# A change to a kernel

A Trainium2 kernel in Tile for eight cores. Each change is traced through the code before it is run; then its result is given, and at the end why.

## The inputs

From the reference program:

~~~python
D_MODEL = 1024
BATCH = 1
SEQ = 1024
DEPTH = 1
CHUNK = 64
MIX_W = D_MODEL
FOX_W = MIX_W // 2
LRU_W = MIX_W - FOX_W
FOX_HEADS = 8
FOX_HD = FOX_W // FOX_HEADS
LRU_BLOCKS = 8
LRU_BW = LRU_W // LRU_BLOCKS
LRU_C = 8.0
CONV_K = 4
D_FF = 4 * D_MODEL
Q_BLOCK = 128
LN_EPS = 1e-5
DN_ALPHA = (2.0 * DEPTH) ** 0.25
DN_BETA = (8.0 * DEPTH) ** -0.25
Q_OFF = 0
K_OFF = Q_OFF + FOX_W
V_OFF = K_OFF + FOX_W
LX_OFF = V_OFF + FOX_W
LG_OFF = LX_OFF + LRU_W
FG_OFF = LG_OFF + LRU_W
IN_COLS = FG_OFF + FOX_HEADS
kernel_name = "fox_rglru_macaron_deepnorm_block"
_drawn_inputs = setup_float32
def setup_float32(seed: int = 0) -> dict:
    key = jax.random.key(0)
    ks = iter(jax.random.split(key, 32))
    f32 = jnp.float32
    def nrm(shape, scale):
        return jax.random.normal(next(ks), shape, f32) * scale
    d_in, d_ff = D_MODEL ** -0.5, D_FF ** -0.5
    x = jax.random.normal(next(ks), (BATCH, SEQ, D_MODEL), f32)
    w_in = nrm((DEPTH, D_MODEL, IN_COLS), d_in)
    w_in = w_in.at[:, :, V_OFF:V_OFF + FOX_W].multiply(DN_BETA)
    a0 = jax.random.uniform(next(ks), (DEPTH, LRU_W), f32, 0.9, 0.999)
    p = a0 ** (1.0 / LRU_C)
    lru_lambda = jnp.log(p) - jnp.log1p(-p)
    return {
        "x": x,
        "ffn1_w_gate": nrm((DEPTH, D_MODEL, D_FF), d_in),
        "ffn1_w_up": nrm((DEPTH, D_MODEL, D_FF), d_in),
        "ffn1_w_down": nrm((DEPTH, D_FF, D_MODEL), d_ff * DN_BETA),
        "ln1_g": 1.0 + nrm((DEPTH, D_MODEL), 0.02),
        "ln1_b": nrm((DEPTH, D_MODEL), 0.02),
        "w_in": w_in,
        "b_forget": 3.0 + nrm((DEPTH, FOX_HEADS), 0.1),
        "conv_w": nrm((DEPTH, CONV_K, LRU_W), CONV_K ** -0.5),
        "conv_b": nrm((DEPTH, LRU_W), 0.02),
        "rg_wa": nrm((DEPTH, LRU_BLOCKS, LRU_BW, LRU_BW), LRU_BW ** -0.5),
        "rg_ba": nrm((DEPTH, LRU_BLOCKS, LRU_BW), 0.02),
        "rg_wx": nrm((DEPTH, LRU_BLOCKS, LRU_BW, LRU_BW), LRU_BW ** -0.5),
        "rg_bx": nrm((DEPTH, LRU_BLOCKS, LRU_BW), 0.02),
        "lru_lambda": lru_lambda,
        "w_out": nrm((DEPTH, MIX_W, D_MODEL), (MIX_W ** -0.5) * DN_BETA),
        "ln2_g": 1.0 + nrm((DEPTH, D_MODEL), 0.02),
        "ln2_b": nrm((DEPTH, D_MODEL), 0.02),
        "ffn2_w_gate": nrm((DEPTH, D_MODEL, D_FF), d_in),
        "ffn2_w_up": nrm((DEPTH, D_MODEL, D_FF), d_in),
        "ffn2_w_down": nrm((DEPTH, D_FF, D_MODEL), d_ff * DN_BETA),
        "ln3_g": 1.0 + nrm((DEPTH, D_MODEL), 0.02),
        "ln3_b": nrm((DEPTH, D_MODEL), 0.02),
    }
def setup_float32(seed=0):
    import zlib
    import numpy as np
    out = dict(_drawn_inputs(seed))
    spreads = {}
    factors = {'ln1_g': 2.671,
     'b_forget': 64.0,
     'rg_ba': 30.05,
     'rg_bx': 28.697,
     'ln2_g': 2.831,
     'ln2_b': 2.847,
     'ln3_g': 7.538,
     'ln3_b': 7.769}
    for name, (base, spread) in spreads.items():
        noise = np.random.default_rng([zlib.crc32(name.encode()), seed]).standard_normal(out[name].shape)
        drawn = base * np.exp(spread * noise) if base else spread * noise
        out[name] = __import__('jax').numpy.asarray(drawn.astype(out[name].dtype))
    for name, factor in factors.items():
        out[name] = (out[name] * factor).astype(out[name].dtype)
    return out
def setup_inputs():
    return {k: jnp.asarray(v).astype(jnp.bfloat16) for k, v in setup_float32(0).items()}
~~~

## The kernel

This version passes the check below.

~~~python
from concourse import mybir, bass, libnrt
import concourse.tile as tile
from concourse.kernels.custom_comms.operand import DstId, remote_transfer
BF = mybir.dt.bfloat16
F32 = mybir.dt.float32
AF = mybir.ActivationFunctionType
ALU = mybir.AluOpType
AX = mybir.AxisListType
POOL = mybir.EngineType.Pool
SYNC = mybir.DependencyInfo(mybir.DependencyClass.Sync, mybir.DependencyReason.DATA)
ALPHA = 2.0 ** 0.25
EPS = 1e-5
NEG = -1e30
SLOT = 322
def input_shard_spec():
    head = ("hbm", "core_a", "core_b")
    return {
        "ffn1_w_gate": (None, None, "hbm"),
        "ffn1_w_up": (None, None, "hbm"),
        "ffn1_w_down": (None, "hbm", None),
        "ffn2_w_gate": (None, None, "hbm"),
        "ffn2_w_up": (None, None, "hbm"),
        "ffn2_w_down": (None, "hbm", None),
        "b_forget": (None, "hbm"),
        "conv_w": (None, None, head),
        "conv_b": (None, head),
        "rg_wa": (None, head, None, None),
        "rg_ba": (None, head, None),
        "rg_wx": (None, head, None, None),
        "rg_bx": (None, head, None),
        "lru_lambda": (None, head),
    }
def core_of(arm, rank):
    dst = arm.logical - arm.logical % 8 + rank
    ph = libnrt.logical_to_physical_core_id(dst, node_id_4=arm.node_id_4, trn_type="TRN2")
    pa = libnrt.PhysicalAddress.from_phys(ph, node_id=arm.node_id_4)
    return pa, libnrt.get_dma_mask_from_physical(int(arm) % 128, ph)
def engines_from(arm, rank):
    src = arm.logical - arm.logical % 8 + rank
    ph = libnrt.logical_to_physical_core_id(src, node_id_4=arm.node_id_4, trn_type="TRN2")
    return bin(libnrt.get_dma_mask_from_physical(ph, int(arm) % 128)).count("1")
def pair_send(tc, cc, sem, dst, src):
    for arm in tc.SwitchCoreId([POOL], n=128):
        pa, mask = core_of(arm, (arm.logical % 8) ^ 1)
        cc.remote_dma(dst, src, remote_sem=sem, pid=pa.pnc, routing_id=pa.rid, dma_engine_mask=mask)
    cc.wait_inc(sem, 16, acquire=[dst])
def group_send(tc, cc, sem, dst, src):
    for arm in tc.SwitchCoreId([POOL], n=128):
        me = arm.logical % 8
        a, h = me >> 1, me & 1
        dests = []
        for b in range(4):
            pa, mask = core_of(arm, 2 * b + h)
            dests.append((bin(mask).count("1"), b, pa, mask))
        dests.sort(key=lambda t: (t[0], t[1]))
        used, transfers = 0, []
        for _, b, pa, mask in dests:
            take = 0
            for e in range(16):
                if mask >> e & 1 and not used >> e & 1 and bin(take).count("1") < 4:
                    take |= 1 << e
            assert bin(take).count("1") == 4
            used |= take
            transfers.append(
                remote_transfer(
                    dst_ids=[DstId(rid=pa.rid, pnc=pa.pnc)],
                    dma_engine_mask=take,
                    remote_sem=sem.sem,
                    src=src[:, b, :],
                    dst=dst[:, a, :],
                )
            )
        cc.remote_dma_fused(transfers)
    cc.wait_inc(sem, 16, acquire=[dst])
def kernel(tc, ins, outs):
    nc = tc.nc
    V, S, G, T = nc.vector, nc.scalar, nc.gpsimd, nc.tensor
    with (
        tc.sbuf_pool(name="const", bufs=1) as cp,
        tc.sbuf_pool(name="wts", bufs=13) as wp,
        tc.sbuf_pool(name="keep", bufs=1) as kp,
        tc.sbuf_pool(name="tmp", bufs=1) as tp,
        tc.psum_pool(name="pf", bufs=3) as pf,
        tc.psum_pool(name="py", bufs=2) as py,
        tc.psum_pool(name="pm", bufs=3) as pm,
    ):
        queue = []
        def load(out, in_, paced=True):
            ins = nc.sync.dma_start(out=out, in_=in_)
            if paced and len(queue) > 1:
                tc.add_manual_dep(ins.ins, queue[-2].ins.name, SYNC, reason="few loads ahead of an exchange")
            queue.append(ins)
        def load_gate_up(n):
            gu = []
            for c in range(4):
                pair = []
                for nm in ("gate", "up"):
                    d = ins[f"ffn{n}_w_{nm}"][0].rearrange("(k p) c -> p k c", p=128)
                    pair.append((wp.tile([128, 8, 512], BF, name=f"w{nm}{n}{c}", tag="w"), d))
                for lo in (0, 256):
                    for t, d in pair:
                        for k in (0, 4) if n == 2 else (0,):
                            e = k + 4 if n == 2 else 8
                            load(t[:, k:e, lo : lo + 256], d[:, k:e, c * 512 + lo : c * 512 + lo + 256], n == 2)
                        if n == 1 and not pids:
                            pids.append(nc.sync.partition_id())
                            load_x(0)
                if n == 1 and c == 0:
                    load_x(1)
                gu.append([t for t, _ in pair])
            return gu
        def load_down(n):
            d = ins[f"ffn{n}_w_down"][0].rearrange("(k p) c -> p k c", p=128)
            dn = []
            for col in range(2):
                for kh in range(2):
                    t = wp.tile([128, 8, 512], BF, name=f"wd{n}{col}{kh}", tag="w")
                    step = 2 if n == 2 else 4
                    for lo in range(0, 8, step):
                        load(t[:, lo : lo + step, :],
                             d[:, 8 * kh + lo : 8 * kh + lo + step, col * 512 : (col + 1) * 512], n == 2 or col > 0)
                    dn.append(t)
            return dn
        xs, pids = [], []
        def load_x(half):
            xr = kp.tile([128, 1024], BF, name=f"x{half}", tag=f"x{half}")
            load(xr[:], ins["x"][0][bass.ds((pids[0] // 2) * 128 + 512 * half, 128), :], False)
            xs.append(xr)
        loading = tc.manual_schedule(engines={mybir.EngineType.SP})
        loading.__enter__()
        w1 = (load_gate_up(1), load_down(1))
        wi = [wp.tile([128, 8, 2, 256], BF, name=f"wi{p}", tag="w") for p in range(2)]
        wv = cp.tile([128, 8, 260], BF, name="wv")
        w_in = ins["w_in"][0].rearrange("(k p) c -> p k c", p=128)
        hs = pids[0] % 2
        for k in (0, 4):
            load(wv[:, k : k + 4, 0:256], w_in[:, k : k + 4, bass.ds(hs * 256 + 1024, 256)])
        load(wv[:, :, 256:260], w_in[:, :, bass.ds(hs * 4 + 2560, 4)])
        for j, off in enumerate((0, 512, 1536, 2048)):
            for k in (0, 4):
                load(wi[j // 2][:, k : k + 4, j % 2, :], w_in[:, k : k + 4, bass.ds(hs * 256 + off, 256)])
        lnrow = {}
        def norm_rows(i):
            for c in "gb":
                nm = f"ln{i}_{c}"
                lnrow[nm] = cp.tile([128, 1024], BF, name=f"row_{nm}", tag=f"row{i % 2}{c}")
                load(lnrow[nm][:], ins[nm][0:1, :].to_broadcast([128, 1024]))
        norm_rows(1)
        wo = wp.tile([128, 4, 1024], BF, name="wo", tag="w")
        w_out = ins["w_out"][0]
        for lo, off in ((0, 0), (64, 512)):
            for c in (0, 512):
                load(wo[lo : lo + 64, :, c : c + 512],
                     w_out[bass.ds(hs * 256 + off, 256), c : c + 512].rearrange("(s p) c -> p s c", p=64))
        norm_rows(2)
        w2 = (load_gate_up(2), load_down(2))
        loading.__exit__(None, None, None)
        warm = cp.tile([128, 128], BF, name="warm")
        V.memset(warm[:], 0.0)
        ident = cp.tile([128, 128], BF, name="ident")
        nident = cp.tile([128, 128], BF, name="nident")
        maskq = cp.tile([128, 128], BF, name="maskq")
        maskk = cp.tile([128, 128], BF, name="maskk")
        tri = cp.tile([128, 128], F32, name="tri")
        last = cp.tile([128, 128], F32, name="last")
        hident = cp.tile([128, 128], BF, name="hident")
        for t, val in ((ident, 1.0), (nident, -1.0), (hident, 0.5)):
            V.memset(t[:], val)
            G.affine_select(out=t[:], in_=t[:], pattern=[[-1, 128]], compare_op=ALU.is_equal,
                            fill=0.0, base=0, channel_multiplier=1)
        V.memset(maskq[:], 0.0)
        G.affine_select(out=maskq[:], in_=maskq[:], pattern=[[-1, 128]], compare_op=ALU.is_ge,
                        fill=NEG, base=0, channel_multiplier=1)
        V.memset(maskk[:], 0.0)
        G.affine_select(out=maskk[:], in_=maskk[:], pattern=[[1, 128]], compare_op=ALU.is_ge,
                        fill=NEG, base=0, channel_multiplier=-1)
        V.memset(tri[:], -1.0)
        G.affine_select(out=tri[:], in_=tri[:], pattern=[[1, 128]], compare_op=ALU.is_ge,
                        fill=0.0, base=0, channel_multiplier=-1)
        V.memset(last[:], 1.0)
        G.affine_select(out=last[:], in_=last[:], pattern=[[0, 128]], compare_op=ALU.is_ge,
                        fill=0.0, base=-127, channel_multiplier=1)
        vec = cp.tile([40, 128], BF, name="vec")
        V.memset(vec[:], 0.0)
        for i, nm in enumerate(("ln1_g", "ln1_b", "ln2_g", "ln2_b")):
            nc.gpsimd.dma_start(out=vec[8 * i : 8 * i + 8, :], in_=ins[nm][0].rearrange("(k p) -> k p", p=128))
        for lo in (0, 64):
            nc.gpsimd.dma_start(out=vec[32:36, lo : lo + 64], in_=ins["conv_w"][0])
            nc.gpsimd.dma_start(out=vec[36:37, lo : lo + 64], in_=ins["conv_b"][:, :])
            nc.gpsimd.dma_start(out=vec[38:39, lo : lo + 64], in_=ins["lru_lambda"][:, :])
        nc.gpsimd.dma_start(out=vec[37:38, 0:64], in_=ins["rg_ba"][0])
        nc.gpsimd.dma_start(out=vec[37:38, 64:128], in_=ins["rg_bx"][0])
        wax = cp.tile([128, 128], BF, name="wax")
        nc.gpsimd.dma_start(out=wax[64:128, 0:64], in_=ins["rg_wa"][0, 0])
        nc.gpsimd.dma_start(out=wax[64:128, 64:128], in_=ins["rg_wx"][0, 0])
        bfor = cp.tile([128, 4], BF, name="bfor")
        nc.gpsimd.dma_start(out=bfor[:], in_=ins["b_forget"][0:1, :].to_broadcast([128, 4]))
        vecT = cp.tile([128, 40], F32, name="vecT")
        taps = cp.tile([128, 4, 64], BF, name="taps")
        hbias = cp.tile([128, 1], F32, name="hbias")
        csp = cp.tile([128, 2], F32, name="csp")
        lng = {1: vecT[:, 0:8], 2: vecT[:, 16:24]}
        lnb = {1: vecT[:, 8:16], 2: vecT[:, 24:32]}
        def vectors():
            vps = pm.tile([128, 40], BF, name="vps", tag="m")
            T.transpose(vps[:, :], vec[:, :], ident[0:40, 0:40])
            V.tensor_copy(vecT[:], vps[:, :])
            V.tensor_scalar(out=hbias[:], in0=vecT[:, 37:38], scalar1=0.5, scalar2=0.0, op0=ALU.mult, op1=ALU.add)
            S.activation(out=csp[:, 0:1], in_=vecT[:, 38:39], func=AF.Softplus, scale=-1.0)
            table(AF.Tanh)
            for i, m in ((1, -8.0), (0, -4.0)):
                V.tensor_scalar(out=csp[:, i : i + 1], in0=csp[:, 0:1], scalar1=m, scalar2=0.0,
                                op0=ALU.mult, op1=ALU.add)
            for i in range(4):
                V.tensor_scalar(out=taps[64:128, i, :], in0=ident[64:128, 64:128],
                                scalar1=vecT[64:128, 32 + i : 33 + i], scalar2=0.0, op0=ALU.mult, op1=ALU.add)
        def two(shape, dt, name):
            return [kp.tile(shape, dt, name=f"{name}{i}") for i in range(2)]
        rf1, rwo = (two([128, 1024], BF, n) for n in ("rf1", "rwo"))
        rf2 = rf1
        rz = two([128, 4, SLOT], BF, "rz")
        rc = two([128, 4, 2], BF, "rc")
        rm = two([128, 4, 128], BF, "rm")
        ka = kp.tile([128, 1024], BF, name="ka")
        qa = two([128, 512], BF, "qa")
        V.memset(ka[64:128, :], 0.0)
        V.memset(ka[96:97, :], 1.0)
        for t in qa:
            V.memset(t[64:128, :], 0.0)
            V.memset(t[64:67, :], 1.0)
        lxp = kp.tile([128, 3 + 1024], BF, name="lxp")
        V.memset(lxp[64:128, 0:3], 0.0)
        carry = two([128, 5], F32, "carry")
        V.memset(carry[0][:, 0:1], 0.0)
        hcarry = two([128, 1], F32, "hcarry")
        V.memset(hcarry[0][64:128, :], 0.0)
        halves = cp.tile([128, 1], F32, name="halves")
        V.memset(halves[:], -0.5)
        spare = cp.tile([1, 2], F32, name="spare")
        V.memset(spare[:], 0.25)
        ones4 = cp.tile([128, 4], F32, name="ones4")
        V.memset(ones4[:], 1.0)
        def to_columns(src, dst, g=None, b=None):
            p = [pm.tile([128, 4, 128], BF, name="tps", tag="m") for _ in range(2)]
            for k in range(8):
                T.transpose(p[k // 4][:, k % 4, :], src[:, k * 128 : (k + 1) * 128], ident[:])
            if g is None:
                V.tensor_copy(dst[:, 0:4, :], p[0][:])
                S.copy(dst[:, 4:8, :], p[1][:])
            else:
                for k in range(4):
                    V.tensor_scalar(out=dst[:, k, :], in0=p[0][:, k, :], scalar1=g[:, k : k + 1],
                                    scalar2=b[:, k : k + 1], op0=ALU.mult, op1=ALU.add)
                    S.activation(out=dst[:, k + 4, :], in_=p[1][:, k, :], func=AF.Identity,
                                 scale=g[:, k + 4 : k + 5], bias=b[:, k + 4 : k + 5])
        def table(func):
            S.activation(out=spare[:, 1:2], in_=spare[:, 0:1], func=func)
        def gate_up(w, xT, hT, landed):
            def evacuate(i, ps):
                th = tp.tile([128, 256], F32, name="th", tag="th", bufs=3)
                S.activation(out=th[:], in_=ps[:, 0, :], func=AF.Tanh, scale=0.5)
                V.scalar_tensor_tensor(out=th[:], in0=th[:], scalar=1.0, in1=ps[:, 0, :],
                                       op0=ALU.add, op1=ALU.mult)
                V.scalar_tensor_tensor(out=hT[:, i * 256 : (i + 1) * 256], in0=th[:], scalar=0.25 / ALPHA,
                                       in1=ps[:, 1, :], op0=ALU.mult, op1=ALU.mult)
            waiting = []
            for i in range(8):
                c, bp = divmod(i, 2)
                ps = pf.tile([128, 2, 256], F32, name="ps", tag="f")
                for j in range(2):
                    for b in range(2):
                        blk = 2 * bp + b
                        for k in range(8):
                            T.matmul(ps[:, j, b * 128 : (b + 1) * 128],
                                     w[0][c][j][:, k, blk * 128 : (blk + 1) * 128], xT[:, k, :],
                                     start=k == 0, stop=k == 7)
                    if j == 0:
                        while len(waiting) > (1 if held else 0):
                            evacuate(*waiting.pop(0))
                    yield 1.06, 0, landed(2 * i + j + 1)
                waiting.append((i, ps))
            for one in waiting:
                evacuate(*one)
        def down(w, hT, landed, col, out):
            y = py.tile([128, 512], F32, name="y", tag="y")
            for kb in range(16):
                T.matmul(y[:], hT[:, kb * 128 : (kb + 1) * 128], w[1][2 * col + kb // 8][:, kb % 8, :],
                         start=kb == 0, stop=False)
                if kb % 4 == 3 and kb < 15:
                    yield 1.05, 0, landed(16 + 4 * col + kb // 4 + 1)
            out.append(y)
        def reduce_pair(half, name, cc, sems, column, recv, resid, out):
            while holder:
                yield 0, 0.2, 0
            holder.append(recv)
            snd = tp.tile([128, 1024], BF, name="snd", tag="snd", bufs=2)
            st = tp.tile([128, 2, 6], F32, name="st", tag="st", bufs=2)
            s = tp.tile([128, 1024], F32, name="s", tag="s", bufs=2)
            ys = []
            for n in range(2):
                yield from column(n, ys)
                r = slice(n * 512, (n + 1) * 512)
                T.matmul(ys[n][:], hident[:], resid[:, r], start=False, stop=True)
                S.copy(snd[:, r], ys[n][:])
                pair_send(tc, cc, sems[n], recv[:, r], snd[:, r])
                if n == 0:
                    yield 1.3, 0, 0
            held.append(1)
            marks[half].add(name + " sent")
            yield 1.3, 2.4, 0
            for n in range(2):
                r = slice(n * 512, (n + 1) * 512)
                V.tensor_tensor(out=s[:, r], in0=ys[n][:], in1=recv[:, r], op=ALU.add)
                V.bn_stats(out=st[:, n, :], in_=s[:, r])
            holder.clear()
            mv = tp.tile([128, 2], F32, name="mv", tag="mv", bufs=2)
            V.bn_aggr(out=mv[:], in_=st[:])
            rs = tp.tile([128, 3], F32, name="rs", tag="rs", bufs=2)
            V.tensor_scalar(out=rs[:, 2:3], in0=mv[:, 1:2], scalar1=EPS / ALPHA**2, scalar2=0.0,
                            op0=ALU.add, op1=ALU.add)
            G.tensor_tensor(out=rs[:, 0:1], in0=rs[:, 2:3], in1=halves[:, 0:1], op=ALU.pow)
            V.scalar_tensor_tensor(out=rs[:, 1:2], in0=mv[:, 0:1], scalar=-1.0, in1=rs[:, 0:1],
                                   op0=ALU.mult, op1=ALU.mult)
            xn = tp.tile([128, 1024], BF, name="xn", tag="xn", bufs=2)
            V.tensor_scalar(out=xn[:, 0:640], in0=s[:, 0:640], scalar1=mv[:, 0:1], scalar2=rs[:, 0:1],
                            op0=ALU.subtract, op1=ALU.mult)
            S.activation(out=xn[:, 640:1024], in_=s[:, 640:1024], func=AF.Identity, scale=rs[:, 0:1], bias=rs[:, 1:2])
            out.append(xn)
            marks[half].add(name + " rows")
            yield 0, 4.2, 0
        def layer_norm_mid(i, xn, half, out):
            xT = kp.tile([128, 8, 128], BF, name=f"xT{i}{half}", tag=f"xT{half}")
            to_columns(xn, xT, lng[i], lnb[i])
            def rows():
                ax = kp.tile([128, 1024], BF, name=f"ax{i}{half}", tag=f"ax{half}")
                G.tensor_tensor(out=ax[:], in0=xn[:], in1=lnrow[f"ln{i}_g"][:], op=ALU.mult)
                G.tensor_tensor(out=ax[:], in0=ax[:], in1=lnrow[f"ln{i}_b"][:], op=ALU.add)
                return ax
            out.extend((xT, rows))
            held.clear()
            yield 0.6, 1.3, 0
        def mix_in(cc, half, sems, xT):
            zs = kp.tile([128, 4, SLOT], BF, name=f"zs{half}", tag="zs")
            cs_ = tp.tile([128, 4, 2], BF, name="cs_", tag="cs_", bufs=2)
            G.memset(zs[:, :, 320:322], 1.0)
            vf = pm.tile([128, 260], F32, name="vf", tag="m")
            for k in range(8):
                T.matmul(vf[:], xT[:, k, :], wv[:, k, :], start=k == 0, stop=k == 7)
            f = tp.tile([128, 12], F32, name="f", tag="f", bufs=2)
            V.tensor_tensor(out=f[:, 0:4], in0=vf[:, 256:260], in1=bfor[:], op=ALU.add)
            S.activation(out=f[:, 8:12], in_=f[:, 0:4], func=AF.Softplus, scale=-1.0)
            table(AF.Tanh)
            V.tensor_copy(zs[:, :, 256:320], vf[:, 0:256].rearrange("p (s c) -> p s c", s=4))
            yield 1.1, 0, 0
            for part in range(2):
                zp = []
                for w in range(2):
                    z = pm.tile([128, 2, 128], F32, name="zp", tag="m")
                    for j in range(2):
                        for k in range(8):
                            T.matmul(z[:, j, :], wi[part][:, k, w, j * 128 : (j + 1) * 128],
                                     xT[:, k, :], start=k == 0, stop=k == 7)
                    zp.append(z)
                    if part == 0 and w == 0:
                        cs = pm.tile([128, 4], F32, name="cs", tag="m")
                        T.matmul(cs[:], tri[:], f[:, 8:12], start=True, stop=True)
                        V.tensor_copy(cs_[:].bitcast(F32), cs[:].unsqueeze(2))
                        group_send(tc, cc, sems[0], rc[half][:], cs_[:])
                lo = 64 * part
                for odd in range(2):
                    dst = zs[lo : lo + 64, odd:4:2, :]
                    if part == 0:
                        S.mul(dst[:, :, 0:128], zp[0][64 * odd : 64 * odd + 64], 0.125)
                    else:
                        S.copy(dst[:, :, 0:128], zp[0][64 * odd : 64 * odd + 64])
                    V.tensor_copy(dst[:, :, 128:256], zp[1][64 * odd : 64 * odd + 64])
                if part == 0:
                    yield 2.2, 0, 0
            group_send(tc, cc, sems[1], rz[half][:], zs[:])
            marks[half].add("z sent")
            yield 2.2, 2.2, 0
        def forget_sums(half):
            c = rc[half][:].bitcast(F32)
            own = tp.tile([128, 4, 1], F32, name="c", tag="c", bufs=2)
            V.tensor_copy(own[:], c)
            tot = pm.tile([128, 4], F32, name="tot", tag="m")
            T.matmul(tot[:], last[:], own[:, :, 0], start=True, stop=True)
            V.tensor_tensor_scan(out=carry[half][:, 1:5], data0=ones4[:], data1=tot[:], initial=carry[half][:, 0:1],
                                 op0=ALU.mult, op1=ALU.add)
            if half == 0:
                V.tensor_copy(carry[1][:, 0:1], carry[0][:, 4:5])
            neg = tp.tile([128, 4], F32, name="neg", tag="neg", bufs=2)
            V.scalar_tensor_tensor(out=neg[:], in0=carry[half][:, 0:4], scalar=-1.0, in1=own[:, :, 0],
                                   op0=ALU.mult, op1=ALU.subtract)
            t3 = tp.tile([128, 4, 3], BF, name="t3", tag="t3", bufs=2)
            V.tensor_copy(t3[:, :, 0], neg[:])
            V.tensor_tensor(out=neg[:], in0=neg[:], in1=t3[:, :, 0], op=ALU.subtract)
            V.tensor_copy(t3[:, :, 1], neg[:])
            V.tensor_tensor(out=t3[:, :, 2], in0=neg[:], in1=t3[:, :, 1], op=ALU.subtract)
            yield 0, 1.4, 0
            rows = pm.tile([128, 512], F32, name="rows", tag="m")
            for b in range(4):
                T.matmul(rows[64:67, b * 128 : (b + 1) * 128], t3[:, b, :], ident[:], start=True, stop=True)
            S.copy(ka[64:67, half * 512 : half * 512 + 512], rows[64:67, :])
            yield 0.3, 0.5, 0
        def heads(half, mix):
            yield from forget_sums(half)
            r, q = rz[half], qa[half]
            k0 = t0 = half * 512
            P = slice(64, 128)
            def t(name, dt=F32):
                return tp.tile([128, 512], dt, name=name, tag=name)
            V.tensor_copy(q[0:64, :].rearrange("p (s c) -> p s c", s=4), r[0:64, :, 0:128])
            V.tensor_copy(ka[0:64, k0 : k0 + 512].rearrange("p (s c) -> p s c", s=4), r[0:64, :, 128:256])
            V.tensor_copy(lxp[P, 3 + t0 : 3 + t0 + 512].rearrange("p (s c) -> p s c", s=4), r[P, :, 0:128])
            lg = r[P, :, 128:256]
            g = t("g")
            g4 = g[P, :].rearrange("p (s c) -> p s c", s=4)
            S.activation(out=g4, in_=lg, func=AF.Square)
            G.tensor_scalar(out=g[P, :], in0=g[P, :], scalar1=0.044715, scalar2=1.0, op0=ALU.mult, op1=ALU.add)
            G.tensor_tensor(out=g4, in0=g4, in1=lg, op=ALU.mult)
            yield 0, 1.0, 0
            mx = tp.tile([128, 8], F32, name="mx", tag="mx", bufs=2)
            mb = tp.tile([128, 4], BF, name="mb", tag="mb", bufs=2)
            u = th = a = b = None
            for i in range(4):
                for ch in range(half + 1):
                    sp = pm.tile([128, 512], F32, name="sp", tag="m")
                    n = 512 if ch < half else i * 128
                    lhs = q[0:67, i * 128 : (i + 1) * 128]
                    if n:
                        T.matmul(sp[:, 0:n], lhs, ka[0:67, ch * 512 : ch * 512 + n], start=True, stop=True)
                    if ch == half:
                        d = slice(n, n + 128)
                        T.matmul(sp[:, d], lhs, ka[0:67, k0 + n : k0 + n + 128], start=True, stop=False)
                        T.matmul(sp[:, d], ident[:], maskq[:], start=False, stop=True)
                        n += 128
                    V.reduce_max(out=mx[:, 2 * i + ch : 2 * i + ch + 1], in_=sp[:, 0:n], axis=AX.X)
                if half:
                    V.tensor_tensor(out=mx[:, 2 * i : 2 * i + 1], in0=mx[:, 2 * i : 2 * i + 1],
                                    in1=mx[:, 2 * i + 1 : 2 * i + 2], op=ALU.max)
                if half and i:
                    yield 0.6, 0.8, 0
                if i == 0:
                    cu = pm.tile([128, 512], F32, name="cu", tag="m")
                    for j in range(4):
                        T.matmul(cu[P, :], taps[P, j, :], lxp[P, t0 + j : t0 + j + 512], start=j == 0, stop=j == 3)
                    u = t("u", BF)
                    S.activation(out=u[P, :], in_=cu[P, :], func=AF.Identity, bias=vecT[P, 36:37])
                elif i == 1:
                    gp = pm.tile([128, 512], F32, name="gp", tag="m")
                    T.matmul(gp[:], wax[P, :], u[P, :], start=True, stop=True)
                    th = t("gth")
                    S.activation(out=th[:], in_=gp[:], func=AF.Tanh, scale=0.5, bias=hbias[:])
                    a = t("a")
                    b = t("b")
                    S.activation(out=b[P, :], in_=th[0:64, :], func=AF.Exp, scale=csp[0:64, 1:2], bias=csp[0:64, 1:2])
                    V.tensor_scalar(out=b[P, :], in0=b[P, :], scalar1=-1.0, scalar2=-1.0, op0=ALU.mult, op1=ALU.max)
                    S.activation(out=a[P, :], in_=th[0:64, :], func=AF.Exp, scale=csp[0:64, 0:1], bias=csp[0:64, 0:1])
                    S.activation(out=g[P, :], in_=g[P, :], func=AF.Tanh, scale=0.7978845608028654)
                elif i == 2:
                    S.activation(out=b[P, :], in_=b[P, :], func=AF.Sqrt, bias=1.0)
                    table(AF.Exp)
                    G.tensor_scalar(out=g[P, :], in0=g[P, :], scalar1=1.0, scalar2=0.5, op0=ALU.add, op1=ALU.mult)
                    G.tensor_tensor(out=g4, in0=g4, in1=lg, op=ALU.mult)
                    V.scalar_tensor_tensor(out=th[P, :], in0=th[P, :], scalar=1.0, in1=u[P, :],
                                           op0=ALU.add, op1=ALU.mult)
            V.tensor_copy(mb[:], mx[:, 0:8:2])
            yield 2.0 + half, 2.0 + 2.5 * half, 0
            mr = pm.tile([128, 512], F32, name="mr", tag="m")
            for i in range(4):
                T.matmul(mr[96:97, i * 128 : (i + 1) * 128], mb[:, i : i + 1], nident[:], start=True, stop=True)
            S.copy(q[96:97, :], mr[96:97, :])
            V.scalar_tensor_tensor(out=b[P, :], in0=b[P, :], scalar=0.5, in1=th[P, :], op0=ALU.mult, op1=ALU.mult)
            V.tensor_tensor_scan(out=b[P, :], data0=a[P, :], data1=b[P, :], initial=hcarry[half][P, 0:1],
                                 op0=ALU.mult, op1=ALU.add)
            if half == 0:
                V.tensor_copy(hcarry[1][P, :], b[P, 511:512])
            V.scalar_tensor_tensor(out=mix[P, :, :], in0=g4, scalar=1.0 / ALPHA,
                                   in1=b[P, :].rearrange("p (s c) -> p s c", s=4), op0=ALU.mult, op1=ALU.mult)
            yield 0.2, 0.8, 0
            pts = []
            for j in range(4 * half + 4):
                jj = j - 4 * half
                q0 = max(0, jj) * 128
                sp = pm.tile([128, 512], F32, name="sp", tag="m")
                lhs = ka[0:97, j * 128 : (j + 1) * 128]
                if jj >= 0:
                    T.matmul(sp[:, q0 : q0 + 128], lhs, q[0:97, q0 : q0 + 128], start=True, stop=False)
                    T.matmul(sp[:, q0 : q0 + 128], ident[:], maskk[:], start=False, stop=True)
                    if q0 + 128 < 512:
                        T.matmul(sp[:, q0 + 128 : 512], lhs, q[0:97, q0 + 128 : 512], start=True, stop=True)
                else:
                    T.matmul(sp[:, :], lhs, q[0:97, :], start=True, stop=True)
                pt = tp.tile([128, 512], BF, name="pt", tag="pt", bufs=8)
                S.activation(out=pt[:, q0:512], in_=sp[:, q0:512], func=AF.Exp)
                pts.append(pt)
                if j % 2:
                    yield 0.6, 0.4, 0
            o = pm.tile([128, 4, 65], F32, name="o", tag="m")
            for i in range(4):
                n = 4 * half + i + 1
                for j in range(n):
                    T.matmul(o[:, i, :], pts[j][:, i * 128 : (i + 1) * 128],
                             rz[j // 4][:, j % 4, 256:321], start=j == 0, stop=j == n - 1)
            rcp = tp.tile([128, 4], F32, name="rcp", tag="rcp", bufs=2)
            V.reciprocal(out=rcp[:], in_=o[:, :, 64])
            on = tp.tile([128, 4, 64], BF, name="on", tag="on", bufs=2)
            V.scalar_tensor_tensor(out=on[:], in0=o[:, :, 0:64], scalar=1.0 / ALPHA,
                                   in1=rcp[:].unsqueeze(2).to_broadcast([128, 4, 64]), op0=ALU.mult, op1=ALU.mult)
            yield 0.5 + half, 0.9, 0
            ot = pm.tile([64, 4, 128], BF, name="ot", tag="m")
            for i in range(4):
                T.transpose(ot[:, i, :], on[:, i, :], ident[:])
            V.tensor_copy(mix[0:64, :, :], ot[:])
            yield 0.3, 0, 0
        def mix_out(half, n, out):
            y = py.tile([128, 512], F32, name="yo", tag="y")
            for s in range(4):
                T.matmul(y[:], rm[half][:, s, :], wo[:, s, n * 512 : (n + 1) * 512], start=s == 0, stop=False)
            out.append(y)
            yield from ()
        def finish(cc, sems, half, xn):
            ob = kp.tile([128, 1024], BF, name=f"ob{half}", tag=f"x{half}")
            width = 1024 // len(sems)
            for n, sem in enumerate(sems):
                r = slice(n * width, (n + 1) * width)
                V.tensor_tensor(out=ob[:, r], in0=xn[:, r], in1=lnrow["ln3_g"][:, r], op=ALU.mult)
                V.tensor_tensor(out=ob[:, r], in0=ob[:, r], in1=lnrow["ln3_b"][:, r], op=ALU.add)
                for arm in tc.SwitchCoreId([POOL], n=128):
                    me = arm.logical % 8
                    a, hh = me >> 1, me & 1
                    rows = slice(64 * hh, 64 * hh + 64)
                    pa, mask = core_of(arm, 0)
                    cc.remote_dma(fin[half][rows, a, r], ob[rows, r], remote_sem=sem,
                                  pid=pa.pnc, routing_id=pa.rid, dma_engine_mask=mask)
                    if me == 0:
                        cc.wait_inc(sem, sum(engines_from(arm, k) for k in range(8)), acquire=[fin[half][:, :, r]])
                nc.sync.dma_start(
                    out=outs[0][0][512 * half : 512 * half + 512, r].rearrange("(a p) d -> p a d", p=128),
                    in_=fin[half][:, :, r],
                )
        fin = []
        holder = []
        held = []
        mixs = two([128, 4, 128], BF, "mixs")
        stack = []
        def exchange(sems, bufs):
            if stack:
                stack.pop().__exit__(None, None, None)
            block = tc.collective(replica_groups=[list(range(8))], shared_outs=[t[:] for t in bufs], sems=sems)
            cc = block.__enter__()
            stack.append(block)
            return cc
        cc1 = exchange(6, (rf1[0], rf1[1], rc[0], rz[0]))
        later = {}
        def second():
            if "2" not in later:
                later["2"] = exchange(8, (rm[0], rwo[0], rc[1], rz[1], rm[1], rwo[1]))
            return later["2"]
        def third():
            if "3" not in later:
                later["3"] = exchange(7, (rf2[0], rf2[1], fin[0], fin[1]))
            return later["3"]
        def landed1(i):
            return 15.2 + 1.6 * i - 1.0
        def landed2(i):
            return 70 + 2.0 * i
        marks = [set(), set()]
        def ffn(n, half, xT, out):
            w, landed = ((w1, landed1), (w2, landed2))[n - 1]
            hT = tp.tile([128, 2048], BF, name=f"hT{n}{half}", tag="hT", bufs=2)
            yield from gate_up(w, xT, hT, landed)
            out.append(lambda col, l: down(w, hT, landed, col, l))
        def chain(half):
            xT0 = kp.tile([128, 8, 128], BF, name=f"xT0{half}", tag=f"xT{half}")
            to_columns(xs[half], xT0)
            yield 0.8, 0.8, landed1(0)
            l = []
            yield from ffn(1, half, xT0, l)
            column, l, m = l[0], [], []
            def column1(n, out):
                yield from column(n, out)
                if half == 0 and n == 0:
                    vectors()
            yield from reduce_pair(half, "ffn1", cc1, cc1.sems[4 * half : 4 * half + 2], column1, rf1[half], xs[half], l)
            marks[half].add("ffn1")
            yield from layer_norm_mid(1, *l, half, m)
            cc = cc1 if half == 0 else second()
            xT, rows = m
            yield from mix_in(cc, half, cc.sems[2:4] if half == 0 else cc.sems[3:5], xT)
            yield from heads(half, mixs[half])
            cc = second()
            sems = cc.sems[0:3] if half == 0 else cc.sems[5:8]
            group_send(tc, cc, sems[0], rm[half][:], mixs[half][:])
            marks[half].add("mixed")
            ax = rows()
            yield 0, 2.0, 0
            l, m = [], []
            yield from reduce_pair(half, "mix", cc, sems[1:], lambda n, out: mix_out(half, n, out), rwo[half], ax, l)
            marks[half].add("out")
            yield from layer_norm_mid(2, *l, half, m)
            xT, rows = m
            ax = rows()
            marks[half].add("ffn2")
            l = []
            yield from ffn(2, half, xT, l)
            while half == 0 and "ffn2" not in marks[1]:
                yield 0, 0.3, 0
            if not fin:
                fin.extend(wp.tile([128, 4, 1024], BF, name=f"fin{i}", tag="w") for i in range(2))
                for i in range(2):
                    G.memset(fin[i][:], 0.0)
                norm_rows(3)
            cc = third()
            m = []
            yield from reduce_pair(half, "out", cc, cc.sems[3 * half : 3 * half + 2], l[0], rf2[half], ax, m)
            held.clear()
            finish(cc, cc.sems[2:3] if half == 0 else cc.sems[5:7], half, *m)
        def rank(half):
            return (("ffn1" not in marks[half] or "ffn2" in marks[half]), half)
        engines = {mybir.EngineType.PE, mybir.EngineType.DVE, mybir.EngineType.Activation}
        with tc.manual_schedule(engines=engines):
            wps = pf.tile([128, 512], F32, name="wps", tag="f")
            for i in range(40):
                T.matmul(wps[:, 0:128], warm[:], warm[:], start=True, stop=True)
            running = {h: chain(h) for h in range(2)}
            ready = {0: 0.0, 1: 19.5}
            now = 13.8
            def step(h):
                nonlocal now
                try:
                    cost, wait, at = next(running[h])
                except StopIteration:
                    del running[h]
                    return
                now += cost
                ready[h] = max(now + wait, at)
            def merge(done):
                nonlocal now
                while running and not done():
                    able = [h for h in running if ready[h] <= now]
                    if able:
                        step(min(able, key=rank))
                    else:
                        now = min(ready[h] for h in running)
            def until(h, mark):
                nonlocal now
                while mark not in marks[h]:
                    now = max(now, ready[h])
                    step(h)
            merge(lambda: "z sent" in marks[0])
            until(1, "ffn1 sent")
            until(0, "mixed")
            until(1, "ffn1 rows")
            until(0, "mix sent")
            until(1, "z sent")
            until(0, "ffn2")
            merge(lambda: False)
            stack.pop().__exit__(None, None, None)
~~~

## The check

Each version is built for the chip and then run in the instruction-level simulator with its race detector on. The run must end, and the outputs must be finite and agree with the reference within bounds. A version can fail by a data race, a semaphore race, a deadlock, NaN or inf, wrong values, a read of memory that it has not written, or a refusal by the build. The simulator fills memory that was never written with NaN and refuses most reads of bytes that still belong to an earlier tile. Tile gives a tile its slot at its first write; tiles of one tag take their slots in the order in which the code first writes them, while other ready work may be reordered; a deadlock over slots is found when the kernel is built. The race detector takes semaphore waits and drains, with what follows from them, as order. Queue order serves between TensorE's matmuls and transposes, except in the row-tile case below; on another engine it does not order a compute instruction's write after an earlier compute instruction's read, whatever the distance. It also counts as data races, when nothing orders them, two engines on one PSUM bank and 32-partition quadrant, reads included; two matmuls from different row tiles of one tiling mode into one bank and quadrant; and two Pool instructions in which different Q7 cores both read or both write the same 16 partitions, the cores being counted from each operand's start partition. A wait on an engine's compute instruction covers its earlier compute instructions. Most reads of SBUF or PSUM bytes last written under another tensor's name are refused, padding included.

## Change 1, to the kernel above

~~~diff
--- before.py
+++ after.py
@@ -77,7 +77,7 @@
     V, S, G, T = nc.vector, nc.scalar, nc.gpsimd, nc.tensor
     with (
         tc.sbuf_pool(name="const", bufs=1) as cp,
-        tc.sbuf_pool(name="wts", bufs=13) as wp,
+        tc.sbuf_pool(name="wts", bufs=12) as wp,
         tc.sbuf_pool(name="keep", bufs=1) as kp,
         tc.sbuf_pool(name="tmp", bufs=1) as tp,
         tc.psum_pool(name="pf", bufs=3) as pf,
@@ -129,7 +129,7 @@
         loading = tc.manual_schedule(engines={mybir.EngineType.SP})
         loading.__enter__()
         w1 = (load_gate_up(1), load_down(1))
-        wi = [wp.tile([128, 8, 2, 256], BF, name=f"wi{p}", tag="w") for p in range(2)]
+        wi = [cp.tile([128, 8, 2, 256], BF, name=f"wi{p}", tag=f"wi{p}") for p in range(2)]
         wv = cp.tile([128, 8, 260], BF, name="wv")
         w_in = ins["w_in"][0].rearrange("(k p) c -> p k c", p=128)
         hs = pids[0] % 2
@@ -216,7 +216,8 @@
                                 scalar1=vecT[64:128, 32 + i : 33 + i], scalar2=0.0, op0=ALU.mult, op1=ALU.add)
         def two(shape, dt, name):
             return [kp.tile(shape, dt, name=f"{name}{i}") for i in range(2)]
-        rf1, rwo = (two([128, 1024], BF, n) for n in ("rf1", "rwo"))
+        rf1 = two([128, 1024], BF, "rf1")
+        rwo = [rf1[0], kp.tile([128, 1024], BF, name="rwo")]
         rf2 = rf1
         rz = two([128, 4, SLOT], BF, "rz")
         rc = two([128, 4, 2], BF, "rc")
@@ -257,7 +258,7 @@
             S.activation(out=spare[:, 1:2], in_=spare[:, 0:1], func=func)
         def gate_up(w, xT, hT, landed):
             def evacuate(i, ps):
-                th = tp.tile([128, 256], F32, name="th", tag="th", bufs=3)
+                th = tp.tile([128, 256], F32, name="th", tag="th", bufs=2)
                 S.activation(out=th[:], in_=ps[:, 0, :], func=AF.Tanh, scale=0.5)
                 V.scalar_tensor_tensor(out=th[:], in0=th[:], scalar=1.0, in1=ps[:, 0, :],
                                        op0=ALU.add, op1=ALU.mult)
@@ -306,6 +307,8 @@
                 if n == 0:
                     yield 1.3, 0, 0
             held.append(1)
+            if name == "ffn1":
+                table(AF.Softplus)
             marks[half].add(name + " sent")
             yield 1.3, 2.4, 0
             for n in range(2):
@@ -351,6 +354,7 @@
             S.activation(out=f[:, 8:12], in_=f[:, 0:4], func=AF.Softplus, scale=-1.0)
             table(AF.Tanh)
             V.tensor_copy(zs[:, :, 256:320], vf[:, 0:256].rearrange("p (s c) -> p s c", s=4))
+            marks[half].add("gates")
             yield 1.1, 0, 0
             for part in range(2):
                 zp = []
@@ -404,15 +408,15 @@
             S.copy(ka[64:67, half * 512 : half * 512 + 512], rows[64:67, :])
             yield 0.3, 0.5, 0
         def heads(half, mix):
-            yield from forget_sums(half)
             r, q = rz[half], qa[half]
             k0 = t0 = half * 512
             P = slice(64, 128)
+            yield from forget_sums(half)
+            V.tensor_copy(lxp[P, 3 + t0 : 3 + t0 + 512].rearrange("p (s c) -> p s c", s=4), r[P, :, 0:128])
+            V.tensor_copy(q[0:64, :].rearrange("p (s c) -> p s c", s=4), r[0:64, :, 0:128])
+            V.tensor_copy(ka[0:64, k0 : k0 + 512].rearrange("p (s c) -> p s c", s=4), r[0:64, :, 128:256])
             def t(name, dt=F32):
                 return tp.tile([128, 512], dt, name=name, tag=name)
-            V.tensor_copy(q[0:64, :].rearrange("p (s c) -> p s c", s=4), r[0:64, :, 0:128])
-            V.tensor_copy(ka[0:64, k0 : k0 + 512].rearrange("p (s c) -> p s c", s=4), r[0:64, :, 128:256])
-            V.tensor_copy(lxp[P, 3 + t0 : 3 + t0 + 512].rearrange("p (s c) -> p s c", s=4), r[P, :, 0:128])
             lg = r[P, :, 128:256]
             g = t("g")
             g4 = g[P, :].rearrange("p (s c) -> p s c", s=4)
@@ -422,7 +426,12 @@
             yield 0, 1.0, 0
             mx = tp.tile([128, 8], F32, name="mx", tag="mx", bufs=2)
             mb = tp.tile([128, 4], BF, name="mb", tag="mb", bufs=2)
-            u = th = a = b = None
+            cu = pf.tile([128, 512], F32, name="cu", tag="f")
+            for j in range(4):
+                T.matmul(cu[P, :], taps[P, j, :], lxp[P, t0 + j : t0 + j + 512], start=j == 0, stop=j == 3)
+            u = t("u", BF)
+            S.activation(out=u[P, :], in_=cu[P, :], func=AF.Identity, bias=vecT[P, 36:37])
+            th = a = b = None
             for i in range(4):
                 for ch in range(half + 1):
                     sp = pm.tile([128, 512], F32, name="sp", tag="m")
@@ -441,14 +450,8 @@
                                     in1=mx[:, 2 * i + 1 : 2 * i + 2], op=ALU.max)
                 if half and i:
                     yield 0.6, 0.8, 0
-                if i == 0:
-                    cu = pm.tile([128, 512], F32, name="cu", tag="m")
-                    for j in range(4):
-                        T.matmul(cu[P, :], taps[P, j, :], lxp[P, t0 + j : t0 + j + 512], start=j == 0, stop=j == 3)
-                    u = t("u", BF)
-                    S.activation(out=u[P, :], in_=cu[P, :], func=AF.Identity, bias=vecT[P, 36:37])
-                elif i == 1:
-                    gp = pm.tile([128, 512], F32, name="gp", tag="m")
+                if i == 1:
+                    gp = pf.tile([128, 512], F32, name="gp", tag="f")
                     T.matmul(gp[:], wax[P, :], u[P, :], start=True, stop=True)
                     th = t("gth")
                     S.activation(out=th[:], in_=gp[:], func=AF.Tanh, scale=0.5, bias=hbias[:])
@@ -470,7 +473,7 @@
             mr = pm.tile([128, 512], F32, name="mr", tag="m")
             for i in range(4):
                 T.matmul(mr[96:97, i * 128 : (i + 1) * 128], mb[:, i : i + 1], nident[:], start=True, stop=True)
-            S.copy(q[96:97, :], mr[96:97, :])
+            V.tensor_copy(q[96:97, :], mr[96:97, :])
             V.scalar_tensor_tensor(out=b[P, :], in0=b[P, :], scalar=0.5, in1=th[P, :], op0=ALU.mult, op1=ALU.mult)
             V.tensor_tensor_scan(out=b[P, :], data0=a[P, :], data1=b[P, :], initial=hcarry[half][P, 0:1],
                                  op0=ALU.mult, op1=ALU.add)
@@ -543,7 +546,7 @@
         fin = []
         holder = []
         held = []
-        mixs = two([128, 4, 128], BF, "mixs")
+        mixs = [kp.tile([128, 4, 128], BF, name=f"mixs{i}", tag="mixs") for i in range(2)]
         stack = []
         def exchange(sems, bufs):
             if stack:
@@ -560,6 +563,11 @@
             return later["2"]
         def third():
             if "3" not in later:
+                norm_rows(3)
+                for i in range(2):
+                    fin.append(cp.tile([128, 4, 1024], BF, name=f"fin{i}", tag=f"wi{i}"))
+                    for b in range(4):
+                        load(fin[i][:, b, :], ins["x"][0][128 * b : 128 * b + 128, :])
                 later["3"] = exchange(7, (rf2[0], rf2[1], fin[0], fin[1]))
             return later["3"]
         def landed1(i):
@@ -607,11 +615,6 @@
             yield from ffn(2, half, xT, l)
             while half == 0 and "ffn2" not in marks[1]:
                 yield 0, 0.3, 0
-            if not fin:
-                fin.extend(wp.tile([128, 4, 1024], BF, name=f"fin{i}", tag="w") for i in range(2))
-                for i in range(2):
-                    G.memset(fin[i][:], 0.0)
-                norm_rows(3)
             cc = third()
             m = []
             yield from reduce_pair(half, "out", cc, cc.sems[3 * half : 3 * half + 2], l[0], rf2[half], ax, m)
@@ -654,7 +657,10 @@
             until(0, "mixed")
             until(1, "ffn1 rows")
             until(0, "mix sent")
+            until(1, "gates")
+            until(0, "mix rows")
             until(1, "z sent")
             until(0, "ffn2")
+            merge(lambda: "mix sent" in marks[1])
             merge(lambda: False)
             stack.pop().__exit__(None, None, None)
~~~

### Trace

1. The diff, hunk by hunk.
   - `wts` goes from 13 slots to 12.
   - `wi0`/`wi1` move to `cp` under their own tags.
   - `rwo[0]` becomes `rf1[0]`.
   - `th` goes from 3 slots to 2.
   - `table(AF.Softplus)` is added after the ffn1 send.
   - A mark `"gates"` is added in `mix_in`.
   - In `heads` the three unpacking copies change order. The convolution moves ahead of the score loop. `cu` and `gp` move from pool `pm` to `pf` tag `f`.
   - `q[96:97]` is evacuated by DVE instead of ScalarE.
   - `mixs[0]`/`mixs[1]` share one slot.
   - `norm_rows(3)` and `fin` move into `third()`. `fin` takes tags `wi0`/`wi1` and is filled by loads of x instead of a memset.
   - Two `until` calls and a split `merge` are added.

2. SBUF bytes per partition, after.
   - `wts`: 12 × 8192 = 98304.
   - `const`: wv 4160, four LN rows 8192, wi 16384, eight 256-byte tiles 2048, tri/last/taps 1536, small ones 208. Sum 32528.
   - `keep`: x 4096, rf1 4096, rwo 2048, rz 5152, rc 32, rm 2048, ka 2048, qa 2048, lxp 2054, carries 48, xT 4096, ax 4096, zs 2576, mixs 1024. Sum 35462.
   - `tmp`: th 2048, hT 8192, snd 4096, s 8192, xn 4096, g/gth/a/b 8192, u 1024, pt 8192, on 1024, small ones 488. Sum 45544.
   - Total 211838. The SBUF page of the Trainium skill gives about 208 KiB usable, so about 1,000 bytes remain.
   - Rounding each tile up to 32 bytes adds about 670: const 144, keep 186, tmp 344. It fits with roughly 300 bytes left. A coarser rounding would not fit, so a small risk remains. Against the passing version, growth is 8192 − 2048 − 1024 − 1024 = 4096.

3. Do 12 `w` slots deadlock?
   - Write order: 8 gate/up and 4 down tiles of ffn1 fill slots 0 to 11. `wo` is tile 13, then ffn2's 12 tiles follow, to tile 25.
   - `wo` needs the first gate tile, freed after half 1's `gate_up` at i = 1. That is traced before `until(1, "ffn1 sent")` ends, while `wo` is first read in half 0's `mix_out` later. `wi` no longer stands in this chain.
   - Tiles 14 to 21 are ffn2 gate/up, and tiles 22 to 24 take the last freed ffn1 slots.
   - Tile 25, the last `wd2`, has no ffn1 slot left and needs `wo` released, so half 1's `mix_out` must come first. Could half 0's `down` block PE ahead of it? `while half == 0 and "ffn2" not in marks[1]` stands before half 0's `reduce_pair`, and the mark is set after half 1's `mix_out`. The cycle does not arise.

4. `fin` on wi's slots: who writes it first, and is the slot free?
   - `load(fin[i][:, b, :], ins["x"][0][128*b : 128*b+128, :])` runs for b = 0..3. Each covers 128 × 1024, so all 8192 bytes of a partition are written under fin's name. Rows end at 512, inside 1024.
   - `wi` was last read by half 1's `mix_in`, traced long before `third()`. Half 0 reaches `third()` only after half 1's `"ffn2"`, and half 1 only after its own.
   - The row tiles of LN3 reuse LN1's, whose last readers are the `rows()` calls after each half's `"mixed"`, also earlier.
   - `load` paces on `queue[-2]`. The preceding load, tile 25, waits only on half 1's `mix_out`, so the SP queue does not close a cycle with the exchange.

5. Can a peer's write into `fin` meet the local load? `exchange(7, (..., fin[0], fin[1]))` is called after the loads and names fin as shared outputs. The block's opening therefore has the load as an earlier writer of its buffers, as it had the memset, and Tile tracks the DMA's completion. Core 0 receives `fin[half][rows, a, r]` for 4 values of a and 2 of the row half, so every byte is replaced before its output DMA. Other cores emit x where they emitted zeros. Both are finite, and neither is the result. The harness's reading of those cores is not printed, but zeros there could not have been the reference either.

6. `rwo[0] = rf1[0]`: three blocks use it.
   - Block 1 receives half 0's ffn1. Its reader, `V.tensor_tensor(out=s[:, r], in0=ys[n][:], in1=recv[:, r], ...)`, is traced before half 0's `mix_in`.
   - Block 2 opens at half 0's `"mixed"` and names the buffer again, so its readiness has to follow that read.
   - Block 2's own reader runs at `"mix rows"`, and block 3 opens after both halves' `"ffn2"`.
   - `rf1[1]`'s block-1 sends and waits are traced in `until(1, "ffn1 sent")`, before block 2 opens. `rwo[1]` is separate. No block names the buffer twice: block 2 lists `rwo` only, block 3 `rf2` only. Semaphore slices are unchanged.

7. `pf` slots with `cu` and `gp`.
   - In `gate_up` with `held` set, at most two tiles (i−1 and the current i) are unevacuated at any yield, because the tile before them was evacuated at j == 0. `cu` takes the third. Its ScalarE read is issued in the same step, so `gp` can reuse that slot, and `gp`'s Tanh frees it for the next `ps`.
   - For half 0's `heads`, half 1's `gate_up` is already complete. For half 1's, half 0's ffn2 `gate_up` runs with `held` cleared, one tile pending. No slot cycle.
   - Each tile is one 2 KiB bank. 3 + 2 + 3 makes 8 as before.

8. The moved convolution reads `lxp[P, t0+j : t0+j+512]`. The `lxp` copy now precedes it directly, columns 0 to 2 are memset, and for half 1 columns 512 to 514 come from half 0. `taps` and `vecT` are written in `vectors()` during half 0's first down column. `u` is defined before i == 1 uses it, and `th`, `a`, `b` still start as None and are set at i == 1.

9. `V.tensor_copy(q[96:97, :], mr[96:97, :])` reads one PSUM operand and writes bf16 to SBUF, both at partition 96. The PSUM page lets VectorE read PSUM at any dtype. `mr` depends on `mb`, an earlier DVE instruction, so DVE does not wait on itself.

10. `mixs` sharing. Half 1's first write, the DVE gated product into `mix[P]`, waits for half 0's `group_send` of `mixs[0]`, issued at half 0's `"mixed"`, well before. Half 1 writes both partition halves before its own send, so no stale byte is read.

11. New order: `until(1, "gates")`, then `until(0, "mix rows")`.
   - After half 1's gates, both reads of `vf` and the `f`, `zs` writes are issued, so no `pm` tile waits behind half 0's DVE work. That work waits on the pair's data, sent in `until(0, "mix sent")` on every core.
   - `holder` is filled by half 0 and cleared at its rows. Half 1 does not enter `reduce_pair` meanwhile.
   - `xn`, `s` and `st` third allocations take half 0's ffn1 slots, released by its `rows()` call at `"mixed"`.
   - `"gates"` is certain to be set, since the mark precedes a yield.

12. `th` with two slots: ScalarE waits on DVE work issued two evacuations earlier, no cycle. `table(AF.Softplus)` writes only `spare[:, 1:2]`, which nothing reads, from 0.25. The split `merge` adds no constraint.

13. Weighing. No order, slot or value fault was found. The riskiest new access is the remote write into `fin` after local DMA loads in wi's slots, closed by naming fin in `exchange(7, ...)` after the loads. The remaining risk is the SBUF total, within about 0.3 to 1 KiB of the limit. The forecast is that the version passes.

Verdict before the run: it passes the check (chance of passing: 80 in 100).

### Result

The version passed the check.

## Why change 1 passed

A near version deadlocked:

~~~text
concourse.bass_interp.DeadlockException: Deadlock detected!
Tile wd211_241 (needed by I-242, InstDMACopy from kernel.py::89) is waiting for a slot of tag 'w' of pool 'wts' (bufs=11); all of that tag's slots are held by wd200_226, wd201_231, wd210_236, wgate20_186, wgate21_196, wgate22_206, wgate23_216, wup20_187, wup21_197, wup22_207, wup23_217.
If the tiles on a line above must be live at the same time, raise bufs= for their tag or give some of them another tag.
Core 0, ins I-243, InstDMACopy from kernel.py::89 deadlocked waiting for instruction I-242, InstDMACopy from kernel.py::89 to start in instruction I-243
[cut]
~~~

From that version to this one:

~~~diff
--- before.py
+++ after.py
@@ -78,5 +78,5 @@
     with (
         tc.sbuf_pool(name="const", bufs=1) as cp,
-        tc.sbuf_pool(name="wts", bufs=11) as wp,
+        tc.sbuf_pool(name="wts", bufs=12) as wp,
         tc.sbuf_pool(name="keep", bufs=1) as kp,
         tc.sbuf_pool(name="tmp", bufs=1) as tp,
@@ -217,5 +217,6 @@
         def two(shape, dt, name):
             return [kp.tile(shape, dt, name=f"{name}{i}") for i in range(2)]
-        rf1, rwo = (two([128, 1024], BF, n) for n in ("rf1", "rwo"))
+        rf1 = two([128, 1024], BF, "rf1")
+        rwo = [rf1[0], kp.tile([128, 1024], BF, name="rwo")]
         rf2 = rf1
         rz = two([128, 4, SLOT], BF, "rz")
@@ -258,5 +259,5 @@
         def gate_up(w, xT, hT, landed):
             def evacuate(i, ps):
-                th = tp.tile([128, 256], F32, name="th", tag="th", bufs=3)
+                th = tp.tile([128, 256], F32, name="th", tag="th", bufs=2)
                 S.activation(out=th[:], in_=ps[:, 0, :], func=AF.Tanh, scale=0.5)
                 V.scalar_tensor_tensor(out=th[:], in0=th[:], scalar=1.0, in1=ps[:, 0, :],
@@ -546,5 +547,5 @@
         holder = []
         held = []
-        mixs = two([128, 4, 128], BF, "mixs")
+        mixs = [kp.tile([128, 4, 128], BF, name=f"mixs{i}", tag="mixs") for i in range(2)]
         stack = []
         def exchange(sems, bufs):
~~~

In the near version ffn2's weights are twelve tiles of tag `"w"` (eight gate/up, four down) and `bufs=11`. The message lists eleven of them as holders, and the twelfth, `wd211`, waits; I-243 waits behind I-242. Every holder is an ffn2 tile, so `wo` and ffn1 have already let go, and only ffn2's own reads could free a slot. The deciding rule, from the message and the code: tiles that must be held together need as many slots as there are tiles.

The instruction that keeps the holders from ending is not printed. Likely half 0's later work stands in an engine's order ahead of half 1's last reads of all eleven holders and needs `wd211` or loads behind it; one holder read out would have freed a slot.

`tc.sbuf_pool(name="wts", bufs=12) as wp` gives each ffn2 tile its own slot. Eleven follow freed ffn1 tiles; the last can take `wo`'s, freed after both `mix_out` calls. `while half == 0 and "ffn2" not in marks[1]` puts those ahead of half 0's last `reduce_pair`, the first reader of `wd211`.

The twelfth slot costs 8192 bytes. The `rwo`, `th` and `mixs` hunks return 2048 + 1024 + 1024 = 4096. Unrounded, the total is 211838 of about 212,800; without those savings it is 215934, above the limit (not run).

On a chip. No chip run of this version is shown, and a pass in the simulator leaves that open.

The trace in hindsight. Step 3 decided it: 12 + 1 + 12 = 25 tiles, the last following `wo`, closed by the `while` line. Step 2's sum recounts to 211838, and the pass settles its doubt about rounding.

Step 4, "The preceding load, tile 25", is false: `third()` calls `norm_rows(3)` first, so two LN3 row loads come between `wd211` and `fin`.

Step 11, "released by its rows() call", is false for `s` and `st`: `s` ends with the writes of `xn`, `st` with `bn_aggr`; only `xn` waits for `rows()`. The same step's "`zs` writes are issued" holds only for columns 256 to 321; the other columns are written after the `"gates"` mark.

Step 8, "precedes it directly", is false: the `q` and `ka` copies, the gate work on `g` and a `yield` stand between the `lxp` copy and the convolution. The copy still comes first, so the step's conclusion holds.

Step 5 rested on unseen builder behaviour and on how other cores' outputs are read; the pass supports its conclusion. Step 13 named `fin` the riskiest, while the near run broke on the `"w"` slots of step 3.

To carry over. When a change cuts a weight pool's `bufs`, count the tiles of one tag that a phase holds until its last readers, and check that the slot the final tile takes is freed by work traced before anything that needs that tile.
